# A change to a kernel

A Trainium2 kernel in Tile for eight cores. Each change is traced through the code before it is run; then its result is given, and at the end why.

## The inputs

From the reference program:

~~~python
D_MODEL = 1024
BATCH = 1
SEQ = 512
DEPTH = 1
N_META = 16
NORM_EPS = 1e-6
ATT_HEADS = 8
ATT_QK_DIM = 64
ATT_V_DIM = 2 * ATT_QK_DIM
ATT_QK_WIDTH = ATT_HEADS * 2 * ATT_QK_DIM
ATT_WIDTH = ATT_HEADS * ATT_V_DIM
Q_BLOCK = 128
DN_HEADS = 8
DN_K_DIM = 128
DN_V_DIM = 128
DN_KEY_WIDTH = DN_HEADS * DN_K_DIM
DN_WIDTH = DN_HEADS * DN_V_DIM
DN_CONV = 4
DN_CONV_CH = 2 * DN_KEY_WIDTH + DN_WIDTH
DN_CHUNK = 64
IN_SIZES = (ATT_QK_WIDTH, ATT_QK_WIDTH, ATT_WIDTH, ATT_WIDTH,
            DN_KEY_WIDTH, DN_KEY_WIDTH, DN_WIDTH, DN_WIDTH, DN_HEADS, DN_HEADS,
            D_MODEL, D_MODEL)
IN_DIM = sum(IN_SIZES)
kernel_name = 'hybrid_diffattn_gdn_block'
_drawn_inputs = setup_float32
def setup_float32(seed: int = 0) -> dict:
    key = jax.random.key(0)
    ks = jax.random.split(key, 20)
    nrm = jax.random.normal
    dt = jnp.exp(jax.random.uniform(ks[8], (DEPTH, DN_HEADS)) * (math.log(0.1) - math.log(0.001))
                 + math.log(0.001))
    return {
        'x': nrm(ks[0], (BATCH, SEQ, D_MODEL), jnp.float32),
        'meta_tokens': nrm(ks[1], (N_META, D_MODEL), jnp.float32),
        'norm_w': 1.0 + 0.02 * nrm(ks[2], (DEPTH, D_MODEL), jnp.float32),
        'w_in': nrm(ks[3], (DEPTH, D_MODEL, IN_DIM), jnp.float32) * D_MODEL ** -0.5,
        'lambda_q1': 0.1 * nrm(ks[4], (DEPTH, ATT_QK_DIM), jnp.float32),
        'lambda_k1': 0.1 * nrm(ks[5], (DEPTH, ATT_QK_DIM), jnp.float32),
        'lambda_q2': 0.1 * nrm(ks[6], (DEPTH, ATT_QK_DIM), jnp.float32),
        'lambda_k2': 0.1 * nrm(ks[7], (DEPTH, ATT_QK_DIM), jnp.float32),
        'attn_norm_w': 1.0 + 0.02 * nrm(ks[9], (DEPTH, ATT_V_DIM), jnp.float32),
        'conv_w': nrm(ks[10], (DEPTH, DN_CONV, DN_CONV_CH), jnp.float32) * DN_CONV ** -0.5,
        'a_log': jnp.log(jax.random.uniform(ks[11], (DEPTH, DN_HEADS), jnp.float32, 1.0, 16.0)),
        'dt_bias': dt + jnp.log(-jnp.expm1(-dt)),
        'dn_norm_w': 1.0 + 0.02 * nrm(ks[12], (DEPTH, DN_V_DIM), jnp.float32),
        'w_branch_attn': nrm(ks[13], (DEPTH, ATT_WIDTH, D_MODEL), jnp.float32) * ATT_WIDTH ** -0.5,
        'w_branch_delta': nrm(ks[14], (DEPTH, DN_WIDTH, D_MODEL), jnp.float32) * DN_WIDTH ** -0.5,
        'w_out': nrm(ks[15], (DEPTH, D_MODEL, D_MODEL), jnp.float32) * D_MODEL ** -0.5,
        'final_norm_w': 1.0 + 0.02 * nrm(ks[16], (D_MODEL,), jnp.float32),
    }
def setup_float32(seed=0):
    import zlib
    import numpy as np
    out = dict(_drawn_inputs(seed))
    spreads = {}
    factors = {'norm_w': 3.842,
     'lambda_k1': 7.321,
     'lambda_q2': 7.785,
     'lambda_k2': 2.936,
     'attn_norm_w': 8.0,
     'dn_norm_w': 8.0,
     'final_norm_w': 2.856}
    for name, (base, spread) in spreads.items():
        noise = np.random.default_rng([zlib.crc32(name.encode()), seed]).standard_normal(out[name].shape)
        drawn = base * np.exp(spread * noise) if base else spread * noise
        out[name] = __import__('jax').numpy.asarray(drawn.astype(out[name].dtype))
    for name, factor in factors.items():
        out[name] = (out[name] * factor).astype(out[name].dtype)
    return out
def setup_inputs():
    return {k: jnp.asarray(v).astype(jnp.bfloat16) for k, v in setup_float32(0).items()}
~~~

## The kernel

This version passes the check below. Parts that the changes do not touch are left out, as marked.

~~~python
import contextlib
import numpy as np
import ml_dtypes
from concourse import mybir
import concourse.bass as bass
A = mybir.AluOpType
AF = mybir.ActivationFunctionType
BF = mybir.dt.bfloat16
F32 = mybir.dt.float32
I32 = mybir.dt.int32
X = mybir.AxisListType.X
GROUPS = [list(range(8))]
OFF = dict(aq=0, ak=1024, av=2048, az=3072, dq=4096, dk=5120, dv=6144, dz=7168, ga=8208, gd=9232)
def input_shard_spec():
    return {}
def _consts():
    r = np.arange(128)
    p, c = r[:, None], r[None, :]
    q, d = p % 32, np.arange(32)[None, :]
    parts = dict(
        U=(p <= c),
        L=(p > c),
        ones=np.ones((128, 128)),
        pair=(p % 32 == c % 32),
        negm=np.where(c > p, -1e30, 0.0),
        i32=(q == d),
        u32=(q <= d),
        tok=(c[:, 0:5] < 4) | (p < 16),
        Lb=(p > c) & (p // 32 == c // 32),
        m8=(q // 8 == d // 8) & (q < d),
        l8=(q // 16 == d // 16) & (q % 16 < 8) & (d % 16 >= 8),
        l16=(q < 16) & (d >= 16),
    )
    cols, at, arrs = 0, {}, []
    for k, v in parts.items():
        v = np.broadcast_to(v, (128, v.shape[1])).astype(np.float32)
        at[k] = (cols, cols + v.shape[1])
        cols += v.shape[1]
        arrs.append(v)
    cb = np.concatenate(arrs, 1).astype(ml_dtypes.bfloat16)
    ident = (p == c).astype(ml_dtypes.bfloat16)
    return ident, cb, at
ORDER = """
56 0 47 167 54 48 -512 51 308 1 52 -512 363 53 55 49 -512 50 -512 -512 -320 65 93 66 59 60 61 62 63 64 -160 57 -64
73 74 58 67 68 92 69 70 -128 91 -128 95 71 81 82 75 76 77 78 72 79 119 80 -96 89 94 90 83 84 85 116 86 87 88 97
-512 118 -512 125 120 -512 111 126 112 -512 98 -384 121 113 135 114 127 136 128 99 122 96 129 123 137 124 100 115
143 144 138 184 102 183 145 130 146 117 147 148 139 131 185 479 140 478 480 101 141 132 481 133 134 149 202 -256
482 150 483 142 107 153 151 152 292 182 294 108 154 296 168 298 347 300 175 104 -64 169 170 187 186 171 172 110 188
176 177 173 178 179 103 189 484 174 486 180 488 490 190 109 225 492 494 181 -128 227 496 105 498 191 485 226 487
500 489 228 106 229 230 231 491 192 -128 232 502 193 233 324 503 194 325 195 504 196 505 197 198 506 203 507 234
199 208 155 508 200 210 509 213 201 206 212 493 207 495 510 497 209 499 -192 211 235 156 501 -192 204 511 302 304
205 306 217 218 219 220 236 221 222 566 157 567 223 569 237 570 349 568 351 353 355 571 357 359 361 241 572 214 309
573 215 240 238 574 293 239 295 161 297 242 216 299 575 301 243 303 576 364 305 610 599 611 348 159 350 612 352 354
356 358 224 360 362 -192 323 244 371 162 -192 307 577 246 245 613 316 614 -192 247 615 158 -192 317 249 248 616 617
618 619 318 319 620 320 600 621 601 602 321 622 -512 250 160 623 -512 322 251 -352 625 252 310 311 312 683 624 313
-192 626 253 314 -192 557 627 372 254 603 373 628 374 315 -192 604 255 629 630 -256 378 256 257 375 379 380 644 381
376 258 -192 382 383 384 259 385 554 512 377 555 386 260 556 -192 270 326 261 265 327 328 271 266 329 262 513 514
515 267 516 517 263 558 330 518 519 272 520 268 521 522 523 331 524 273 525 526 527 559 528 332 274 275 264 529 530
560 531 333 532 276 533 534 561 535 269 536 277 537 538 562 539 540 334 541 278 280 -192 587 279 281 343 563 335
565 336 337 564 338 344 578 284 339 282 345 -192 588 285 542 340 543 590 346 283 589 -192 341 286 -192 288 342 287
-192 391 392 544 289 591 365 366 393 402 290 394 -192 367 291 368 433 403 369 434 592 406 407 408 409 435 370 410
436 593 396 387 437 595 438 439 594 596 440 388 395 404 597 411 598 441 412 389 413 414 579 405 545 546 547 415 605
606 442 418 419 548 549 550 580 551 420 390 552 397 443 398 416 631 399 581 400 -64 430 431 417 582 432 421 553 632
633 401 607 583 422 584 445 608 444 585 446 609 447 586 448 449 659 450 660 423 451 424 452 661 425 695 453 427 426
428 645 646 647 429 648 696 454 649 634 635 684 697 685 455 163 457 698 164 458 686 166 165 459 699 687 460 650 461
700 688 462 636 463 456 651 464 701 637 662 663 -64 638 465 639 652 664 653 640 654 466 641 655 656 665 689 642 702
657 703 467 643 704 468 658 469 690 705 470 666 691 667 692 471 693 472 473 694 668 474 -512 475 -512 -512 476 -288
669 477 670 -256 706 671 707 672 708 709 710 711 712 713 673 714 674 675 716 676 677 678 679 680 -512 681 -512 -512
715 -512 682 -320 718 717 730 719 720 -448 731 721 -512 -512 722 732 723 -512 -288 733 724 734 725 735 736 737 729
728 727 726 739 738 740 741
"""
class View:
    def __init__(self, root, pr, idx, build, whole=False):
        self.root, self.pr, self.idx, self.build, self.whole = root, pr, idx, build, whole
    def __getitem__(self, key):
        key = key if isinstance(key, tuple) else (key,)
# ... lines 77 to 84 left out
        for k in rest:
            if not isinstance(k, (int, slice)):
                whole, k = True, slice(0, 1)
            nk.append(k)
        idx = self.idx[(slice(None),) + tuple(nk)]
        return View(self.root, pr, idx, lambda: self.build()[key], whole)
    def _chain(self, idx, name, *a, **k):
        return View(self.root, self.pr, idx, lambda: getattr(self.build(), name)(*a, **k), self.whole)
    def rearrange(self, pat, **k):
        l, r = pat.split("->")
        if "(" in r:
            idx = self.idx.reshape(1, -1)
        else:
            idx = self.idx.reshape(1, k["a"], -1)
        return self._chain(idx, "rearrange", pat, **k)
    def unsqueeze(self, d):
        return self._chain(np.expand_dims(self.idx, d), "unsqueeze", d)
    def to_broadcast(self, shape):
        return self._chain(np.broadcast_to(self.idx, [1] + list(shape[1:])), "to_broadcast", shape)
    def bitcast(self, dt):
        return self._chain(self.idx, "bitcast", dt)
    @property
    def n(self):
        return int(np.prod(self.idx.shape[1:]))
class Root:
    def __init__(self, shape, dt, psum=None, tile=None, alloc=None):
        self.shape, self.dt, self.psum, self.tile, self.alloc = shape, dt, psum, tile, alloc
        self.size = int(np.prod(shape[1:]))
        self.acc, self.ops = [], []
        self.mates, self.slot = [], None
    def real(self):
        if self.tile is None:
            self.tile = self.alloc()
        return self.tile
    def __getitem__(self, key):
        v = View(self, (0, self.shape[0]), np.arange(self.size).reshape([1] + list(self.shape[1:])), lambda: self.real()[:])
        return v if isinstance(key, slice) and key == slice(None) else v[key]
class Op:
    __slots__ = ("i", "name", "eng", "fn", "cost", "lat", "deps", "succ", "prio", "start", "end", "roots", "bonus", "mode", "cols")
class Plan:
    LAT = {"PE": 0.19, "DVE": 0.14, "ACT": 0.14, "POOL": 0.16, "EXT": 0.0, "COL": 0.0}
    def __init__(self):
        self.ops = []
        self.bufs = {}
        self.grp = None
    def psum(self, pool, tag, bufs):
        self.bufs[tag] = bufs
        def alloc(shape, dt=F32, name=None):
            nm = name or "p" + tag
            return Root(shape, dt, tag, None, lambda: pool.tile(shape, dt, name=nm, tag=tag))
        return alloc
    @contextlib.contextmanager
    def group(self):
        self.grp = []
        yield
        g, self.grp = self.grp, None
        def fn():
            for x in g:
                x[0]()
        total = (sum(x[1][0] for x in g) + 0.02, g[0][1][1], sum(x[1][2] for x in g))
        self.add("PE", fn, total, [v for x in g for v in x[2]], [v for x in g for v in x[3]])
    def add(self, eng, fn, cost, reads, writes, lat=None, bonus=0.0):
        if self.grp is not None and eng == "PE":
            self.grp.append((fn, cost, reads, writes))
            return None
        o = Op()
        o.i, o.eng, o.fn, o.bonus = len(self.ops), eng, fn, bonus
        o.cost, o.mode, o.cols = cost if isinstance(cost, tuple) else (cost, None, 0.0)
        o.lat = self.LAT[eng] if lat is None else lat
        o.deps, o.succ, o.start, o.end, o.roots = {}, [], None, None, []
        for views, wr in ((reads, False), (writes, True)):
            for v in views:
                r = v.root
                if r.psum:
                    m = None
                elif v.whole:
                    m = np.ones(r.size, bool)
                else:
                    m = np.zeros(r.size, bool)
                    m[v.idx.ravel()] = True
                for (j, w2, pr2, m2) in r.acc:
                    if j == o.i or j in o.deps:
                        continue
                    if r.psum:
                        o.deps[j] = 1
                    elif (wr or w2) and pr2[0] < v.pr[1] and v.pr[0] < pr2[1] and (m2 & m).any():
                        o.deps[j] = 1
                r.acc.append((o.i, wr, v.pr, m))
                if r.psum and r not in o.roots:
                    o.roots.append(r)
                    r.ops.append(o)
        for j in o.deps:
            self.ops[j].succ.append(o.i)
        self.ops.append(o)
        return o
    def ready(self, view, t):
        o = self.add("EXT", None, 0.0, [], [view], 0.0)
        o.start, o.end = t, t
class Eng:
    def __init__(self, plan, name, real):
        self._p, self._n, self._r = plan, name, real
    def __getattr__(self, m):
        def call(*a, bonus=0.0, **k):
            views = [x for x in list(a) + list(k.values()) if isinstance(x, View)]
            outs = [k[x] for x in ("out", "accum_out") if isinstance(k.get(x), View)]
            if a and isinstance(a[0], View) and "out" not in k:
                outs.append(a[0])
            reads = [v for v in views if all(v is not o for o in outs)]
            def fn():
                f = lambda x: x.build() if isinstance(x, View) else x
                getattr(self._r, m)(*[f(x) for x in a], **{n: f(x) for n, x in k.items()})
            self._p.add(self._n, fn, self.cost(m, outs[0], reads, k), reads, outs, bonus=bonus)
        return call
    def cost(self, m, out, reads, k):
        n = out.n
        ps = any(v.root.psum for v in reads + [out])
        f32 = any(v.root.dt != BF for v in reads + [out] if v.n > 8)
        if self._n == "PE":
            rows = reads[0].pr[1] - reads[0].pr[0]
            m = out.pr[1] - out.pr[0]
            w = n * rows / 128
            r32 = lambda v: 32 if v <= 32 else 64 if v <= 64 else 128
            mode = (r32(rows), r32(m))
            if mode != (128, 128) and k.get("tile_position") is not None:
                return (max(n * 0.00052, 0.026) * (0.25 if m == 32 and k["tile_position"][0] in (0, k["tile_position"][1]) else 1.0), mode, w)
            return (max(0.027, (4 if reads[0].root.dt == F32 else 1) * n * 0.00051 + 0.003), mode, w)
        if self._n == "ACT":
            extra = sum(isinstance(k.get(x), View) for x in ("scale", "bias", "accum_out"))
            return 0.05 + 0.00084 * n + (0.04 if not ps else 0.0) + 0.093 * min(extra, 1)
        if self._n == "POOL":
# ... lines 215 to 232 left out
def kernel(tc, ins, outs):
    nc = tc.nc
    plan = Plan()
    V, S, G, T = (Eng(plan, n, e) for n, e in (("DVE", nc.vector), ("ACT", nc.scalar), ("POOL", nc.gpsimd), ("PE", nc.tensor)))
    mm = T.matmul
# ... lines 238 to 241 left out
    with (
        tc.sbuf_pool(name="sb", bufs=1) as sb,
        tc.psum_pool(name="pg", bufs=2) as pg,
        tc.psum_pool(name="ph", bufs=2) as ph,
        tc.psum_pool(name="pa", bufs=1) as pa,
        tc.psum_pool(name="psc", bufs=3) as psc,
    ):
        P, H = plan.psum(pg, "g", 2), plan.psum(ph, "h", 2)
        J, Z = plan.psum(pa, "a", 1), plan.psum(psc, "s", 3)
        uniq = [0]
        def W(shape, dt, name):
            uniq[0] += 1
            return Root(shape, dt, None, sb.tile(shape, dt, name=f"{name}_{uniq[0]}"))
        hpow = W([128, 2, 8], F32, "hpow")
        V.memset(hpow[:, 0, :], -0.5)
        V.memset(hpow[:, 1, :], 0.5)
        def rsqrt(dst, src, w, up=0):
            G.tensor_tensor(out=dst, in0=src, in1=hpow[:, up, 0:w], op=A.pow)
        def load(q, view, src, t):
            q.dma_start(out=view.build(), in_=src)
            plan.ready(view, t)
        SY, GP = nc.sync, nc.gpsimd
        xt = W([128, 5, 1024], BF, "xt")
        ident = W([128, 128], BF, "ident")
        sm, sm2, smn = (W([128, 128], BF, n) for n in ("sm", "sm2", "smn"))
# ... lines 267 to 270 left out
        lamv = W([128, 4, 64], BF, "lamv")
        nc.vector.memset(sm[:].build(), 0.0)
        nc.vector.memset(sm2[:].build(), 0.0)
        nc.vector.memset(smn[:].build(), 0.0)
        for i in range(4):
            load(SY, xt[:, i, :], x[0, i * 128:(i + 1) * 128, :], (3.1, 3.9, 4.7, 5.5)[i])
        load(nc.scalar, ident[:], id_d[:], 2.4)
        load(nc.scalar, smn[0:8, :], ins["norm_w"][0].rearrange("(a b) -> a b", b=128), 3.8)
        load(nc.scalar, xt[0:16, 4, :], ins["meta_tokens"][:, :], 4.0)
        pid = SY.partition_id()
        pid_g = GP.partition_id()
        for s, o in enumerate((1024, 0, 2048)):
            load(GP, sm[4 * s:4 * s + 4, :], ins["conv_w"][0][:, bass.ds(pid_g * 128 + o, 128)], 6.3)
        wt = {}
        def wload(n, t):
            wt[n] = W([128, 8, 128], BF, "w_" + n)
            load(SY, wt[n][:], wv[:, :, bass.ds(pid * 128 + OFF[n], 128)], t)
        wload("dk", 7.0)
        for i in range(2):
            load(SY, wdo[:, :, i:i + 1], wv[:, :, bass.ds(pid + (8200, 8192)[i], 1)], 7.6)
        load(SY, sc[:, 0:1], ins["a_log"][0][bass.ds(pid, 1)].partition_broadcast(128), 8.6)
        load(SY, sc[:, 1:2], ins["dt_bias"][0][bass.ds(pid, 1)].partition_broadcast(128), 8.7)
        load(SY, cb[:], cb_d[:], 9.4)
        wload("dv", 10.8)
# ... lines 295 to 302 left out
        for q in range(4):
            load(SY, xres[32 * q:32 * q + 32, :, :], x[0].rearrange("(h t) c -> t h c", h=2)[bass.ds(pid * 32, 32), :, 256 * q:256 * q + 256], 24.0)
            load(SY, fnw[32 * q:32 * q + 32, :], ins["final_norm_w"][256 * q:256 * q + 256].partition_broadcast(32), 24.0)
        for i, (n, src) in enumerate((("ba", "w_branch_attn"), ("bd", "w_branch_delta"), ("wo", "w_out"))):
            wt[n] = W([128, 8, 1024], BF, "w_" + n)
            for c in range(2):
                load(SY, wt[n][:, :, 512 * c:512 * c + 512], ins[src][0].rearrange("(k p) c -> p k c", p=128)[:, :, 512 * c:512 * c + 512], 28.0 + 6.4 * i + 3.2 * c)
        C = {k: cb[:, a:b] for k, (a, b) in at.items()}
        C["ident"] = ident[:]
        def pidx(n):
            return (128, tcols(n)) if n < 4 else (16, slice(0, 16))
        def proj(name, alloc, src=None, order=range(8)):
            p = alloc([128, 512])
            order = list(order)
            for k in order:
                mm(p[:], lhsT=wt[name][:, k, :], rhs=(src or hnT)[:, k, 16:528], start=k == order[0], stop=k == order[-1])
            return p
        def proj2(name, alloc, order=range(8)):
            ps, order = [alloc([128, 264]) for _ in range(2)], list(order)
            for k in order:
                for h in range(2):
                    mm(ps[h][:], lhsT=wt[name][:, k, :], rhs=hnT[:, k, 264 * h:264 * h + 264], start=k == order[0], stop=k == order[-1])
            return ps
        def tcols(t):
            return slice(16 + 128 * t, 144 + 128 * t) if t < 4 else slice(0, 128)
        def toks(v, t):
            return v[:, tcols(t)]
        def bc(m):
            return C[m].unsqueeze(1).to_broadcast([128, 5, 32])
        def flat(v):
            return v.rearrange("p a b -> p (a b)")
# ... lines 334 to 337 left out
        def filler(n):
            nc.tensor.matmul(pw[:, 0:n].build(), lhsT=wz[:, 0:128].build(), rhs=wz[:, 0:n].build(), start=True, stop=True)
        one1, lnj = W([128, 1], F32, "one1"), W([128, 1], F32, "lnj")
        V.memset(one1[:], 1.0)
        S.activation(out=lnj[:], in_=one1[:], func=AF.Exp, bonus=100.0)
# ... lines 343 to 357 left out
        for t in range(4):
            for k in range(8):
                T.transpose(pA[k // 2][:, k % 2, t * 128:(t + 1) * 128], xt[:, t, k * 128:(k + 1) * 128], C["ident"])
        with plan.group():
          for k in range(8):
            T.transpose(pM[:, k, :], xt[0:16, 4, k * 128:(k + 1) * 128], ident[0:16, 0:16])
        rstd = W([128, 5], F32, "rstd")
        rhl, rl = W([128, 2, 5], BF, "rhl"), W([128, 5], F32, "rl")
        sq = [W([128, 1024], BF, "sq") for _ in range(3)]
        for t in (4, 0, 1, 2, 3):
            n = 128 if t < 4 else 16
            if t in (1, 4):
                V.scalar_tensor_tensor(out=sq[0][0:n, :], in0=xt[0:n, t, :], scalar=1.0, in1=xt[0:n, t, :], op0=A.mult, op1=A.mult, accum_out=ss[0:n, t:t + 1])
            else:
                S.activation(out=sq[2 - (t == 2)][0:n, :], in_=xt[0:n, t, :], func=AF.Square, accum_out=ss[0:n, t:t + 1])
        p = P([128, 32])
        mm(p[:], lhsT=sm[:], rhs=ident[:, 0:32], start=True, stop=True)
# ... lines 375 to 378 left out
        for k in (0, 2, 1, 3, 4, 6, 5, 7):
            src = pA[k // 2][:, k % 2, :]
            if k in (2, 3, 6, 7):
                S.activation(out=hnT[:, k, 16:528], in_=src, func=AF.Copy, scale=nw[:, k:k + 1])
            else:
                V.tensor_scalar(out=hnT[:, k, 16:528], in0=src, scalar1=nw[:, k:k + 1], scalar2=None, op0=A.mult)
        V.tensor_tensor(out=hnT[:, :, 0:16], in0=pM[:], in1=nw[:, 0:8].unsqueeze(2).to_broadcast([128, 8, 16]), op=A.mult)
        for cs in (slice(0, 2), slice(2, 3), slice(3, 5)):
            V.tensor_scalar(out=ss[:, cs], in0=ss[:, cs], scalar1=1024e-6, scalar2=None, op0=A.add)
            rsqrt(rstd[:, cs], ss[:, cs], cs.stop - cs.start)
            V.tensor_copy(out=rhl[:, 0, cs], in_=rstd[:, cs])
# ... lines 390 to 392 left out
        for k in order:
            with plan.group():
                if k == order[0]:
                    mm(flat(pdd[:]), lhsT=wz[:, 0:128], rhs=wz[:, 0:10], start=True, stop=False)
# ... lines 397 to 406 left out
        S.copy(out=rbc[:, 16:528], in_=pr[:])
        S.copy(out=rbc[:, 0:16], in_=prm[:])
# ... lines 409 to 419 left out
        def conv(s, n, p, alloc):
            pad, c = W([128, 532], BF, "pad_" + n), W([128, 528], BF, "c_" + n)
            V.memset(pad[:, 0:3], 0.0)
            for h in range(2):
                hs = slice(264 * h, 264 * h + 264)
                V.tensor_tensor(out=pad[:, 3 + 264 * h:267 + 264 * h], in0=p[h][:], in1=rbc[:, hs], op=A.mult)
                q, th = alloc([128, 264]), ths[(2 * s + h) % 3]
                for t in range(4):
                    mm(q[:], lhsT=diag[:, 4 * s + t, :], rhs=pad[:, t + 264 * h:264 + t + 264 * h], start=t == 0, stop=t == 3)
                S.activation(out=th[:], in_=q[:], func=AF.Tanh, scale=0.5)
                V.scalar_tensor_tensor(out=c[:, hs], in0=th[:], scalar=1.0, in1=q[:], op0=A.add, op1=A.mult)
            return c
        kT = conv(0, "dk", p_dk, P)
        V.tensor_tensor(out=dd[:], in0=pdd[:], in1=rstd[:].unsqueeze(2).to_broadcast([128, 5, 2]), op=A.mult)
        ea = W([128, 1], F32, "ea")
        S.activation(out=ea[:], in_=sc[:, 0:1], func=AF.Exp)
# ... lines 436 to 438 left out
        z2 = W([128, 2, 5], F32, "z2")
        V.tensor_scalar(out=z2[:, 0, :], in0=dd[:, :, 0], scalar1=dtb[:, 0:1], scalar2=None, op0=A.add)
        V.tensor_scalar(out=z2[:, 1, :], in0=dd[:, :, 1], scalar1=-1.0, scalar2=None, op0=A.mult)
        u, y, sp = (W([128, 2, 5], F32, n) for n in ("sp_u", "sp_y", "sp"))
        t2 = W([128, 2, 5], F32, "sp_t")
        V.scalar_tensor_tensor(out=t2[:], in0=z2[:], scalar=-1.0, in1=z2[:], op0=A.mult, op1=A.max)
        S.activation(out=u[:], in_=t2[:], func=AF.Exp, scale=-1.0)
        V.tensor_scalar(out=y[:], in0=u[:], scalar1=0.11463, scalar2=-0.40840, op0=A.mult, op1=A.add)
        V.tensor_tensor(out=y[:], in0=y[:], in1=u[:], op=A.mult)
        V.scalar_tensor_tensor(out=y[:], in0=y[:], scalar=0.98745, in1=u[:], op0=A.add, op1=A.mult)
        S.activation(out=t2[:], in_=y[:], func=AF.Exp, scale=-1.0)
        V.scalar_tensor_tensor(out=t2[:], in0=u[:], scalar=1.0, in1=t2[:], op0=A.add, op1=A.mult)
        V.scalar_tensor_tensor(out=y[:], in0=t2[:], scalar=-1.0, in1=y[:], op0=A.add, op1=A.add)
        V.scalar_tensor_tensor(out=sp[:], in0=z2[:], scalar=0.0, in1=y[:], op0=A.max, op1=A.add)
        g, beta = W([128, 5], F32, "g"), W([128, 5], F32, "beta")
        V.scalar_tensor_tensor(out=g[:], in0=sp[:, 0, :], scalar=nea[:, 0:1], in1=C["tok"], op0=A.mult, op1=A.mult)
        S.activation(out=beta[:], in_=sp[:, 1, :], func=AF.Exp, scale=-1.0)
# ... lines 456 to 464 left out
        S.activation(out=Ec[:], in_=p[:], func=AF.Exp)
# ... lines 466 to 472 left out
        E = W([128, 4, 128], BF, "E")
        S.activation(out=E[:].rearrange("p a b -> p (a b)"), in_=p[:], func=AF.Exp)
# ... lines 475 to 479 left out
        S.activation(out=ex[:], in_=p[:], func=AF.Exp)
# ... lines 481 to 487 left out
        for n in range(5):
            mm(p[:, n:n + 1], lhsT=toks(sqk, n), rhs=C["ones"][:, 0:1], start=True, stop=True)
        V.tensor_scalar(out=ks[:], in0=p[:], scalar1=4e-6, scalar2=None, op0=A.add)
        b, bk, vr_s = W([128, 5], F32, "b"), W([128, 5], F32, "bk"), W([128, 5], F32, "vr_s")
        V.reciprocal(out=b[:], in_=ks[:])
        V.tensor_tensor(out=b[:], in0=b[:], in1=beta[:], op=A.mult)
        pc = P([128, 5, 32])
        with plan.group():
            for n in range(5):
                for q in range(4):
                    o = 16 + 128 * n + 32 * q if n < 4 else 0
                    mm(pc[32 * q:32 * q + 32, n, :], lhsT=kT[:, o:o + 32], rhs=kT[:, o:o + 32], start=True, stop=True, tile_position=(0, 32 * q))
        def cp(name):
            return W([128, 5, 32], BF, name)
        def tmm(*items):
            with plan.group():
                for pt, lhs, r in items:
                    for n in range(5):
                        for q in range(4):
                            qs = slice(32 * q, 32 * q + 32)
                            mm(pt[qs, n, :], lhsT=lhs[qs, n, :], rhs=r[qs, n, :], start=True, stop=True, tile_position=(32 * q, 32 * q))
        N, M, PN, PM = cp("N"), cp("M"), cp("PN"), cp("PM")
# ... lines 510 to 523 left out
        S.copy(out=M2[:], in_=p1[:])
# ... lines 525 to 527 left out
        S.copy(out=NM4[:], in_=p0[:])
        V.tensor_tensor(out=P2[:, 0], in0=PN[:], in1=p1[:, 0], op=A.add)
        V.tensor_tensor(out=P2[:, 1], in0=PM[:], in1=p1[:, 1], op=A.add)
        p0 = P([128, 2, 5, 32])
        tmm((p0[:, 0], P2[:, 1], NM4[:, 0]), (p0[:, 1], P2[:, 0], NM4[:, 1]))
        YT = W([128, 2, 5, 32], BF, "YT8")
        V.tensor_tensor(out=YT[:], in0=P2[:], in1=p0[:], op=A.add)
        Yc, Tc = YT[:, 0], YT[:, 1]
        for lev, Cu in ((8, C8), (16, C16)):
            pq = P([128, 5, 32])
            tmm((pq, Cu, Tc))
            R = cp(f"R{lev}")
# ... lines 540 to 554 left out
        NA = W([128, 4, 2, 128], BF, "NA")
# ... lines 556 to 563 left out
        for bsz, pairs in ((32, (0, 64)), (64, (0,))):
            Qt = W([128, 4, bsz], BF, f"Qt{bsz}")
            for o in pairs:
                lo, hi = slice(o, o + bsz), slice(o + bsz, o + 2 * bsz)
                pq = P([128, 4, bsz])
                with plan.group():
                    for n in range(4):
                        mm(pq[hi, n, :], lhsT=NA[lo, n, 0, hi], rhs=Tl[lo, n, lo], start=True, stop=True, tile_position=(o, o + bsz))
# ... lines 572 to 575 left out
            for o in pairs:
                lo, hi = slice(o, o + bsz), slice(o + bsz, o + 2 * bsz)
                if bsz == 32 and o == 0:
                    pt = P([128, 4, bsz])
                    with plan.group():
                        for n in range(4):
                            mm(pt[hi, n, :], lhsT=Y[hi, n, hi], rhs=Qt[hi, n, :], start=True, stop=True, tile_position=(o + bsz, o + bsz))
                    S.mul(out=Tl[hi, :, lo], in_=pt[hi], mul=-1.0)
                py = P([128, 4, bsz])
                with plan.group():
                    for n in range(4):
                        mm(py[lo, n, :], lhsT=Qt[hi, n, :], rhs=Y[hi, n, hi], start=True, stop=True, tile_position=(o + bsz, o))
# ... lines 588 to 599 left out
        def tb(a):
            return a.unsqueeze(2).to_broadcast([128, 4, 128])
# ... lines 602 to 612 left out
        V.tensor_scalar(out=kd_m[:], in0=pm[:, 0, :], scalar1=bk[:, 4:5], scalar2=None, op0=A.mult)
        V.tensor_scalar(out=rhs_m[:], in0=pm[:, 1, :], scalar1=vr_s[:, 4:5], scalar2=None, op0=A.mult)
        qT = conv(1, "dq", proj2("dq", H), H)
        p = H([128, 512])
        for n in range(4):
            for i in range(2):
                mm(p[:, 128 * n:128 * n + 128], lhsT=gh[:, i, n:n + 1].to_broadcast([128, 128]), rhs=C["U"], start=i == 0, stop=i == 1)
        egb = W([128, 512], BF, "egb")
        S.activation(out=egb[:], in_=p[:], func=AF.Exp)
        for h in range(2):
            p = H([128, 2, 128])
            for j in range(2):
                cs = tcols(2 * h + j)
                mm(p[:, j, :], lhsT=kT[:, cs], rhs=qT[:, cs], start=True, stop=True)
            for j in range(2):
                n = 2 * h + j
                V.scalar_tensor_tensor(out=NA[:, n, 1, :], in0=p[:, j, :], scalar=b[:, n:n + 1], in1=Ex[:, n, :], op0=A.mult, op1=A.mult)
        qe, sqq = W([128, 512], BF, "qe"), W([128, 512], BF, "sqq")
        G.tensor_tensor(out=qe[:], in0=qT[:, 16:528], in1=egb[:], op=A.mult)
        G.tensor_tensor(out=sqq[:], in0=qT[:, 16:528], in1=qT[:, 16:528], op=A.mult)
        pq = H([128, 4])
        for n in range(4):
            mm(pq[:, n:n + 1], lhsT=sqq[:, n * 128:n * 128 + 128], rhs=C["ones"][:, 0:1], start=True, stop=True)
        epq = W([128, 4], F32, "epq")
        V.tensor_scalar(out=epq[:], in0=pq[:], scalar1=1.28e-4, scalar2=5.12e-10, op0=A.mult, op1=A.add)
        p = P([128, 128])
        mm(p[:], lhsT=Ym[:], rhs=rhs_m[:], start=True, stop=True)
        xs_m = W([128, 128], BF, "xs_m")
        V.tensor_copy(out=xs_m[:], in_=p[:])
        St = W([128, 4, 128], BF, "St")
        p = P([128, 128])
        mm(p[:], lhsT=kd_m[:], rhs=xs_m[:], start=True, stop=True)
        V.tensor_copy(out=St[:, 0, :], in_=p[:])
        xk, xv = W([128, 4, 128], BF, "xk"), W([128, 4, 128], BF, "xv")
        p0, p1 = P([128, 4, 128]), P([128, 4, 128])
        for n in range(4):
            mm(p0[:, n, :], lhsT=Y[:, n, :], rhs=rhs[:, n, 1, :], start=True, stop=True)
        S.copy(out=xk[:], in_=p0[:])
        for n in range(4):
            mm(p1[:, n, :], lhsT=Y[:, n, :], rhs=rhs[:, n, 0, :], start=True, stop=True)
        V.tensor_copy(out=xv[:], in_=p1[:])
        An, Qe = W([128, 3, 128], BF, "An"), W([128, 512], BF, "Qe")
        p = P([128, 128])
        mm(p[:], lhsT=xk[:, 0, :], rhs=kd[:, 0, :], start=True, stop=True)
        S.mul(out=An[:, 0, :], in_=p[:], mul=-1.0)
        p = P([128, 2, 128])
        for n in (1, 2):
            mm(p[:, n - 1, :], lhsT=xk[:, n, :], rhs=kd[:, n, :], start=True, stop=True)
        S.mul(out=An[:, 1:3, :], in_=p[:], mul=-1.0)
        for n in range(3):
            p = P([128, 128])
            with plan.group():
                mm(p[:], lhsT=kd[:, n, :], rhs=xv[:, n, :], start=True, stop=False)
                mm(p[:], lhsT=An[:, n, :], rhs=St[:, n, :], start=False, stop=True)
            V.scalar_tensor_tensor(out=St[:, n + 1, :], in0=St[:, n, :], scalar=ex[:, 2, n:n + 1], in1=p[:], op0=A.mult, op1=A.add)
        for h in range(2):
            p = H([128, 256])
            for j in range(2):
                n = 2 * h + j
                mm(p[:, j * 128:(j + 1) * 128], lhsT=xk[:, n, :], rhs=NA[:, n, 1, :], start=True, stop=True)
            V.tensor_tensor(out=Qe[:, 256 * h:256 * h + 256], in0=qe[:, 256 * h:256 * h + 256], in1=p[:], op=A.subtract)
        dests, cell = [], []
        def exchange(dst, src, cost, **pat):
            n = len(dests)
            dests.append(dst)
            def fn():
                cc, d = cell[0], dst.build()
                inc = cc.remote_dma_broadcast_einops(d, src.build(), remote_sem=cc.sems[n], **pat)
                cc.wait_inc(cc.sems[n], inc, acquire=[d])
            plan.add("COL", fn, cost, [src], [dst], lat=1.35)
        def gather(dst, src, cost):
            exchange(dst, src, cost, repeat="R p f -> S p R f")
        zg, sg = {}, {}
        for n in ("az", "dz"):
            p = proj(n, H, hn2)
            th, z, tz = W([128, 512], BF, "thz"), W([128, 512], BF, "zz"), W([128, 512], BF, "tz")
            S.activation(out=th[:], in_=p[:], func=AF.Tanh, scale=0.5)
            S.copy(out=z[:], in_=p[:])
            zg[n] = W([128, 512], BF, "zg_" + n)
            G.tensor_tensor(out=tz[:], in0=th[:], in1=z[:], op=A.mult)
            G.tensor_tensor(out=zg[n][:], in0=tz[:], in1=z[:], op=A.add)
        gs, gr = (W([128, 8, 128], BF, n) for n in ("gs", "gr"))
        for i, n in enumerate(("ga", "gd")):
            p = proj(n, H, hn2)
            for h in range(2):
                S.activation(out=gs[:, :, 64 * i + 32 * h:64 * i + 32 * h + 32], in_=p[:, 256 * h:256 * h + 256].rearrange("p (a b) -> p a b", a=8), func=AF.Tanh, scale=0.5)
        exchange(gr[:], gs[:], 0.75, rearrange="R p S f -> S p R f")
        def blocks(out, name, rhs):
            for r in range(8):
                with plan.group():
                    for k in range(8):
                        mm(out(r), lhsT=wt[name][:, k, 128 * r:128 * r + 128], rhs=rhs(k), start=k == 0, stop=k == 7)
        def head_norm(po, ssn, eps, n0, n1, og, zg, ws, alloc):
            w = n1 - n0
            m2, r = W([128, w], F32, "m2"), W([128, w], F32, "hr")
            V.scalar_tensor_tensor(out=m2[:], in0=ssn, scalar=1.0 / 128, in1=eps, op0=A.mult, op1=A.add)
            rsqrt(r[:], m2[:], w)
            on = W([128, w, 128], BF, "on")
            V.tensor_tensor(out=on[:], in0=po, in1=r[:].unsqueeze(2).to_broadcast([128, w, 128]), op=A.mult)
            pt = alloc([128, w * 128], BF)
            for j in range(w):
                T.transpose(pt[:, 128 * j:128 * j + 128], on[:, j, :], C["ident"])
            V.scalar_tensor_tensor(out=og, in0=pt[:], scalar=ws[:, 0:1], in1=zg[:, n0 * 128:n1 * 128], op0=A.mult, op1=A.mult)
        lp = W([128, 2, 64], F32, "lp")
        V.tensor_tensor(out=lp[:, 0, :], in0=lamv[:, 0, :], in1=lamv[:, 1, :], op=A.mult)
        V.tensor_tensor(out=lp[:, 1, :], in0=lamv[:, 2, :], in1=lamv[:, 3, :], op=A.mult)
        lsum, lexp, nlam = W([128, 2], F32, "lsum"), W([128, 2], F32, "lexp"), W([128, 1], F32, "nlam")
        V.reduce_sum(out=lsum[:], in_=lp[:], axis=X)
        S.activation(out=lexp[:], in_=lsum[:], func=AF.Exp)
        V.tensor_tensor(out=nlam[:], in0=lexp[:, 1:2], in1=lexp[:, 0:1], op=A.subtract)
        V.tensor_scalar(out=nlam[:], in0=nlam[:], scalar1=-0.2, scalar2=None, op0=A.add)
        akT = W([128, 528], BF, "akT")
        p = proj2("ak", Z)
        for h in range(2):
            hs = slice(264 * h, 264 * h + 264)
            V.tensor_tensor(out=akT[:, hs], in0=p[h][:], in1=rbc[:, hs], op=A.mult)
        p = proj("aq", Z)
        for m in range(2):
            ms = slice(64 * m, 64 * m + 64)
            V.tensor_tensor(out=aqz[ms, m, :], in0=p[ms], in1=rbc[ms, 16:528], op=A.mult)
        va = W([128, 4, 128], BF, "va")
        p = Z([128, 4, 128])
        for t in range(4):
            for k in range(8):
                mm(p[:, t, :], lhsT=hn2[:, k, pidx(t)[1]], rhs=wt["av"][:, k, :], start=k == 0, stop=k == 7)
        S.copy(out=va[:], in_=p[:])
        pm = Z([128, 128])
        for k in range(8):
            mm(pm[:], lhsT=toks(hn2[:, k, :], 4), rhs=wt["av"][:, k, :], start=k == 0, stop=k == 7)
        S.copy(out=va_m[0:16], in_=pm[0:16])
        o_a = W([128, 4, 128], F32, "o_a")
        prs = [[W([128, 528], BF, f"pr{m}") for m in range(2)] for _ in range(2)]
        pds = [W([128, 528], BF, "pd") for _ in range(2)]
        ssa, s0s = W([128, 4], F32, "ssa"), W([128, 4], F32, "s0s")
        def scores(i):
            kx = 128 * (i + 1)
            K = kx + 16
            K1 = min(K, 512)
            qs = slice(i * 128, i * 128 + 128)
            mx, nb, rs, rc = (W([128, 2], F32, a) for a in ("mx", "nb", "rs", "rc"))
            sps = []
            for m in range(2):
                s = Z([128, 512])
                for q in sps:
                    q.mates.append(s)
                    s.mates.append(q)
                mm(s[:, 0:K1], lhsT=aqz[:, m, qs], rhs=akT[:, 0:K1], start=True, stop=False)
                mm(s[:, K - 128:K1], lhsT=C["ident"], rhs=C["negm"][:, 0:K1 - K + 128], start=False, stop=True)
                V.reduce_max(out=mx[:, m:m + 1], in_=s[:, 0:K1], axis=X)
                sps.append(s)
            s2 = None
            if i == 3:
# ... lines 765 to 774 left out
            for m in range(2):
                e = prs[i % 2][m]
                S.activation(out=e[:, 0:K1], in_=sps[m][:, 0:K1], func=AF.Exp, scale=0.125, bias=nb[:, m:m + 1], accum_out=rs[:, m:m + 1])
                if i == 3:
                    S.activation(out=e[:, 512:528], in_=s2[:, m, :], func=AF.Exp, scale=0.125, bias=nb[:, m:m + 1], accum_out=rs2[:, m:m + 1])
                pb.append(e)
            if i == 3:
                V.tensor_tensor(out=rs[:], in0=rs[:], in1=rs2[:], op=A.add)
            V.reciprocal(out=rc[:, 1:2], in_=rs[:, 1:2])
            V.scalar_tensor_tensor(out=rc[:, 0:1], in0=rc[:, 1:2], scalar=nlam[:, 0:1], in1=rs[:, 0:1], op0=A.mult, op1=A.mult)
            V.scalar_tensor_tensor(out=s0s[:, i:i + 1], in0=rs[:, 0:1], scalar=1e-6, in1=rs[:, 0:1], op0=A.mult, op1=A.mult)
            return pb, rc
        def values(i, pb, rc):
            kx = 128 * (i + 1)
            K = kx + 16
            pd = pds[i % 2]
            V.scalar_tensor_tensor(out=pd[:, 0:K], in0=pb[1][:, 0:K], scalar=rc[:, 0:1], in1=pb[0][:, 0:K], op0=A.mult, op1=A.add)
            pt = Z([128, 5, 128], BF)
            for t in range(i + 1):
                T.transpose(pt[:, t, :], pd[:, tcols(t)], C["ident"])
            T.transpose(pt[:, 4, :], pd[:, 0:128], C["ident"])
            pT = W([128, 5, 128], BF, "pT")
            S.copy(out=pT[:, 0:i + 1, :], in_=pt[:, 0:i + 1, :])
            S.copy(out=pT[:, 4, :], in_=pt[:, 4, :])
            po = Z([128, 128])
            for t in range(i + 1):
                mm(po[:], lhsT=pT[:, t, :], rhs=va[:, t, :], start=t == 0, stop=False)
            mm(po[:], lhsT=pT[:, 4, :], rhs=va_m[:], start=False, stop=True)
            S.copy(out=o_a[:, i, :], in_=po[:])
            S.activation(out=sq[i % 2][:, 0:128], in_=o_a[:, i, :], func=AF.Square, accum_out=ssa[:, i:i + 1])
        nxt = scores(0)
        for i in range(4):
            cur = nxt
            if i < 3:
                nxt = scores(i + 1)
            values(i, *cur)
        def send(dst, src):
            exchange(dst, src.rearrange("p (a b) -> p a b", a=8), 0.25, rearrange="R p S f -> S p R f")
        ev_a, mg = W([128, 2, 8, 32], BF, "ev_a"), W([128, 2, 8, 32], F32, "mg")
        for h in range(2):
            oga = W([128, 256], BF, "oga")
            head_norm(o_a[:, 2 * h:2 * h + 2, :], ssa[:, 2 * h:2 * h + 2], s0s[:, 2 * h:2 * h + 2], 2 * h, 2 * h + 2, oga[:], zg["az"], wa_s, H)
            send(ev_a[:, h, :, :], oga[:])
        p = H([128, 8, 2, 32])
        blocks(lambda r: p[:, r, :, :], "ba", lambda k: ev_a[:, :, k, :])
        for h in range(2):
            V.scalar_tensor_tensor(out=mg[:, h, :, :], in0=gr[:, :, 32 * h:32 * h + 32], scalar=1.0, in1=p[:, :, h, :], op0=A.add, op1=A.mult)
        pairf = W([128, 128], F32, "pairf")
        G.tensor_copy(out=pairf[:], in_=C["pair"])
        ssd = W([128, 4], F32, "ssd")
        ev_d = W([128, 2, 8, 32], BF, "ev_d")
        for h in range(2):
            po = P([128, 2, 128])
            for j in range(2):
                n = 2 * h + j
                cs = slice(n * 128, n * 128 + 128)
                with plan.group():
                    mm(po[:, j, :], lhsT=NA[:, n, 1, :], rhs=xv[:, n, :], start=True, stop=False)
                    mm(po[:, j, :], lhsT=Qe[:, cs], rhs=St[:, n, :], start=False, stop=True)
            for j in range(2):
                n = 2 * h + j
                S.activation(out=sq[2][:, 128 * n:128 * n + 128], in_=po[:, j, :], func=AF.Square, accum_out=ssd[:, n:n + 1])
            ogh = W([128, 256], BF, "ogh")
            head_norm(po[:], ssd[:, 2 * h:2 * h + 2], epq[:, 2 * h:2 * h + 2], 2 * h, 2 * h + 2, ogh[:], zg["dz"], wd_s, H)
            send(ev_d[:, h, :, :], ogh[:])
        m_alls = []
        p = H([128, 8, 2, 32])
        blocks(lambda r: p[:, r, :, :], "bd", lambda k: ev_d[:, :, k, :])
        for h in range(2):
            md, mT = W([128, 8, 32], F32, "md"), W([128, 8, 32], BF, "mT")
            V.scalar_tensor_tensor(out=md[:], in0=gr[:, :, 64 + 32 * h:96 + 32 * h], scalar=1.0, in1=p[:, :, h, :], op0=A.add, op1=A.mult)
            V.tensor_tensor(out=mT[:], in0=mg[:, h, :, :], in1=md[:], op=A.add)
            m_alls.append(mT)
        for h in range(2):
            p = P([128, 256])
            with plan.group():
              for r in range(8):
                for q in range(4):
                    mm(p[32 * q:32 * q + 32, :], lhsT=m_alls[h][:, r, :], rhs=wt["wo"][:, r, 256 * q:256 * q + 256], start=r == 0, stop=r == 7, tile_position=(0, 32 * q))
            hf = W([128, 256], F32, "hf")
            V.scalar_tensor_tensor(out=hf[:], in0=p[:], scalar=0.5, in1=xres[:, h, :], op0=A.mult, op1=A.add)
            fs, fv, fr = W([128, 1], F32, "fs"), W([128, 1], F32, "fv"), W([128, 1], F32, "fr")
            S.activation(out=sq[2][:, 512 + 256 * h:768 + 256 * h], in_=hf[:], func=AF.Square, accum_out=fs[:])
            p = P([128, 1])
            mm(p[:], lhsT=pairf[:], rhs=fs[:], start=True, stop=True)
            V.tensor_scalar(out=fv[:], in0=p[:], scalar1=1.0 / 1024, scalar2=1e-6, op0=A.mult, op1=A.add)
            rsqrt(fr[:], fv[:], 1)
            fin, fall = W([128, 256], BF, "fin"), W([128, 8, 256], BF, "fall")
            V.scalar_tensor_tensor(out=fin[:], in0=hf[:], scalar=fr[:, 0:1], in1=fnw[:], op0=A.mult, op1=A.mult)
            gather(fall[:], fin[:], 1.5)
            ov = out[0].rearrange("(h r t) (q d) -> h q t r d", h=2, r=8, q=4)[h]
            for q in range(4):
                def store(q=q, fall=fall, ov=ov):
                    (nc.sync if q % 2 else nc.scalar).dma_start(out=ov[q], in_=fall[32 * q:32 * q + 32].build())
                plan.add("COL", store, 0.4, [fall[32 * q:32 * q + 32]], [])
        ENG = mybir.EngineType
        with (
            tc.manual_schedule(engines={ENG.PE, ENG.DVE, ENG.Activation, ENG.Pool}),
            tc.collective(replica_groups=GROUPS, shared_outs=[d.build() for d in dests], sems=len(dests)) as cc,
        ):
            cell.append(cc)
            for i in map(int, ORDER.split()):
                if i < 0:
                    filler(-i)
                else:
                    plan.ops[i].fn()
~~~

## The check

Each version is built for the chip and then run in the instruction-level simulator with its race detector on. The run must end, and the outputs must be finite and agree with the reference within bounds. A version can fail by a data race, a semaphore race, a deadlock, NaN or inf, wrong values, a read of memory that it has not written, or a refusal by the build. The simulator fills memory that was never written with NaN and refuses most reads of bytes that still belong to an earlier tile. Tile gives a tile its slot at its first write; tiles of one tag take their slots in the order in which the code first writes them, while other ready work may be reordered; a deadlock over slots is found when the kernel is built. The race detector takes semaphore waits and drains, with what follows from them, as order. Queue order serves between TensorE's matmuls and transposes, except in the row-tile case below; on another engine it does not order a compute instruction's write after an earlier compute instruction's read, whatever the distance. It also counts as data races, when nothing orders them, two engines on one PSUM bank and 32-partition quadrant, reads included; two matmuls from different row tiles of one tiling mode into one bank and quadrant; and two Pool instructions in which different Q7 cores both read or both write the same 16 partitions, the cores being counted from each operand's start partition. A wait on an engine's compute instruction covers its earlier compute instructions. Most reads of SBUF or PSUM bytes last written under another tensor's name are refused, padding included.

## Change 1, to the kernel above

~~~diff
--- before.py
+++ after.py
@@ -3,6 +3,7 @@
 import ml_dtypes
 from concourse import mybir
 import concourse.bass as bass
+from concourse.libnrt import PhysicalAddress, get_dma_mask_from_physical, logical_to_physical_core_id
 A = mybir.AluOpType
 AF = mybir.ActivationFunctionType
 BF = mybir.dt.bfloat16
@@ -680,8 +681,24 @@
                 inc = cc.remote_dma_broadcast_einops(d, src.build(), remote_sem=cc.sems[n], **pat)
                 cc.wait_inc(cc.sems[n], inc, acquire=[d])
             plan.add("COL", fn, cost, [src], [dst], lat=1.35)
-        def gather(dst, src, cost):
-            exchange(dst, src, cost, repeat="R p f -> S p R f")
+        def collect(dst, src):
+            n = len(dests)
+            dests.append(dst)
+            def fn():
+                cc, d, v = cell[0], dst.build(), src.build()
+                phys = lambda r: logical_to_physical_core_id(r)
+                for arm in tc.SwitchCoreId([mybir.EngineType.Pool], n=128):
+                    rank = arm.logical % 8
+                    base = arm.logical - rank
+                    to = PhysicalAddress.from_phys(phys(base))
+                    cc.remote_dma(
+                        d[:, rank, :], v, remote_sem=cc.sems[n], pid=to.pnc, routing_id=to.rid,
+                        dma_engine_mask=get_dma_mask_from_physical(arm.pa.phys, to.phys),
+                    )
+                    if rank == 0:
+                        inc = sum(bin(get_dma_mask_from_physical(phys(base + r), to.phys)).count("1") for r in range(8))
+                        cc.wait_inc(cc.sems[n], inc, acquire=[d])
+            plan.add("COL", fn, 0.3, [src], [dst], lat=1.35)
         zg, sg = {}, {}
         for n in ("az", "dz"):
             p = proj(n, H, hn2)
@@ -861,7 +878,7 @@
             rsqrt(fr[:], fv[:], 1)
             fin, fall = W([128, 256], BF, "fin"), W([128, 8, 256], BF, "fall")
             V.scalar_tensor_tensor(out=fin[:], in0=hf[:], scalar=fr[:, 0:1], in1=fnw[:], op0=A.mult, op1=A.mult)
-            gather(fall[:], fin[:], 1.5)
+            collect(fall[:], fin[:])
             ov = out[0].rearrange("(h r t) (q d) -> h q t r d", h=2, r=8, q=4)[h]
             for q in range(4):
                 def store(q=q, fall=fall, ov=ov):
~~~

### Trace

1. The diff, hunk by hunk.
- Import hunk: adds `PhysicalAddress`, `get_dma_mask_from_physical` and `logical_to_physical_core_id`. No buffer is touched.
- Exchange hunk: `gather` goes and `collect` comes. It appends `dst` to `dests` (one semaphore `cc.sems[n]`), then runs a Pool switch of 128 arms, each with one `cc.remote_dma` into `d[:, rank, :]`. `cc.wait_inc` appears only under `if rank == 0:`.
- Tail hunk: `gather(fall[:], fin[:], 1.5)` becomes `collect(fall[:], fin[:])`, run once for h=0 and once for h=1. `fin` is [128,256] BF and `fall` is [128,8,256] BF.

2. Names and semaphore indices. `exchange` still serves `gr` (n=0), two `ev_a` sends (1, 2) and two `ev_d` sends (3, 4). The two `collect` calls take n=5 and n=6, so `len(dests)` is 7, as before. `dests.append(dst)` runs while the plan is being built, before `shared_outs=[d.build() for d in dests]`, and `sems=len(dests)` therefore still covers index 6. No other user of `gather` is printed; both its calls came from the loop that was edited. This is consistent.

3. Plan order. `collect` adds one op on "COL", and `gather` through `exchange` also added one "COL" op. Op numbers in `ORDER` therefore do not shift. The list ends with `... 739 738 740 741`, and the stores remain four per half. The changed cost 0.3 only feeds planning; the emission order is the fixed list.

4. Shapes. `d[:, rank, :]` is [128,256], and `v` is the built `fin`, [128,256], both BF. For rank 0 the slice is columns 0 to 255 of the row of 2048, for rank 3 columns 768 to 1023, and for rank 7 columns 1792 to 2047. The eight slices are disjoint and fill `fall` on the core that receives. All operands lie in SBUF, so no PSUM restriction arises. The earlier pattern `"R p f -> S p R f"` put source rank R at axis R of every destination S, so the layout in a receiver is unchanged.

5. Destinations, by hand. With `arm.logical = 0`: rank 0, base 0, `to` is core 0, slice 0. With `arm.logical = 3`: rank 3, base 0, `to` is core 0, slice 3. With `arm.logical = 7`: rank 7, base 0, `to` is core 0, slice 7. Arms 8 to 127 do the same for their own base; only arms 0 to 7 matter for `GROUPS = [list(range(8))]`. Every arm names `to = PhysicalAddress.from_phys(phys(base))`. So core 0 receives eight slices, and cores 1 to 7 receive none. The removed pattern had an S axis on its destination: each of the eight cores received all eight sources.

6. Semaphore count. Question: can the wait on core 0 pass early? Eight remote DMAs reach `cc.sems[n]` on core 0. `inc` sums the population counts of the eight masks for `phys(base + r)` to `to.phys`, r from 0 to 7, which are the same masks that the arms pass as `dma_engine_mask`. The Trainium skill's page "DMA: Bandwidth & Descriptors" says that each participating engine posts one increment after its data and that only the full count means that everything landed. If a remote DMA counts one per engine in the mask, the sum is the full count. The builder's own unit for `remote_dma` is not printed, so this stays open and decides nothing here. Halves h=0 and h=1 use sems 5 and 6, so neither can fill the other's count.

7. Readers of `fall`. The lines are `(nc.sync if q % 2 else nc.scalar).dma_start(out=ov[q], in_=fall[32 * q:32 * q + 32].build())`, for q = 0, 1, 2, 3. No branch on the core id surrounds them; `partition_id` is not used in them, and they are outside the switch. Every core therefore issues them: q=0 reads partitions 0 to 31 over all eight slices, q=3 reads partitions 96 to 127.

8. Question: on core 3, who writes those bytes before the store? Search for writers of `fall`: it is created by `fall = W([128, 8, 256], BF, "fall")`, which calls `sb.tile` with a unique name and writes nothing. There is no memset of it, and no `load` into it. The only op that names it in the write list is `collect`'s, `plan.add("COL", fn, 0.3, [src], [dst], lat=1.35)`. On core 3 that op sends local `fin` to slice 3 of core 0's `fall`. Local `fall` is not touched, even in slice 3, because the destination core is `to`, not the sender.

9. Could the acquire supply the bytes? `acquire=[d]` stands under `rank == 0`, and it orders readers after arriving data; it stores nothing. On core 3 the arm contains no wait, so the switch ends after the send is issued and the stores become free to run. They do not hang: nothing on that path waits for increments that never come. The omission therefore shows as a read, not as a deadlock.

10. Could an earlier tile lend its bytes? The pool has `bufs=1`, and `W` adds a number to each name, giving `fall` for h=0 and for h=1 separate tags and slots. No printed line lets another tile share that slot. On cores 1 to 7 the 8 x 256 BF elements per partition, 4096 bytes, are memory that was never written, in both halves.

11. Value of the stored data. The simulator fills such memory with NaN, so the stores on cores 1 to 7 carry NaN to `out`, or are refused at the read. On core 0 the stored data would be the right result, provided that step 6's count holds.

12. Remaining place: the source. `fin` is written by `V.scalar_tensor_tensor` on the Vector engine and listed as `[src]` for the op; it has its own slot per half and no later writer, so no write can overtake the remote read. Each half also has its own `fall`, so h=1 arrivals cannot land over h=0 data being stored.

13. Space and engine load. `fall` keeps its size and nothing is allocated. The sends are issued from Pool; the Pool op just before in the chain is the `pow` of `rsqrt`, whose result reaches `fin` through the Vector engine, and that dependency is tracked through `fr`.

14. Weighing. The certain fault is met on every schedule: on cores 1 to 7 the four unconditional stores per half read `fall`, which only core 0 now receives. It would escape only if the outputs and reads of the other seven cores went unexamined, which the check's wording does not suggest. The count in step 6 is a possible fault on core 0 and ranks below. Between the read of unwritten memory and the NaN that it delivers, the read comes first. The forecast is a failure by a read of never-written memory, with NaN in the output as its nearest alternative face.

Verdict before the run: it reads memory that it has not written, or goes out of bounds (chance of passing: 13 in 100).

### Result

The version read memory that it had not written, or went out of bounds.

~~~text
concourse.bass_interp.WorkerFailure: Worker process crashed during simulation: 2 (exit code 1), 3 (exit code 1), 4 (exit code 1), 5 (exit code 1), 6 (exit code 1), 7 (exit code 1), 8 (exit code 1)
Worker 2 raised RuntimeError: Attempt to read data for sbuf tensor fall_196_356 (id: 201) accessed memory that's uninitialized
(The other workers' errors are in this exception's `raised`, and on stderr.)
~~~

## Trying a fix

Steps 7, 8 and 10 found this: `fall_196_356` is a `fall` that only core 0 receives, and workers 2 to 8, likely cores 1 to 7, all crash reading theirs. Receiving on one core is the change's aim, so the four unguarded stores per half need its core test.

~~~diff
--- before.py
+++ after.py
@@ -883,5 +883,7 @@
             for q in range(4):
                 def store(q=q, fall=fall, ov=ov):
-                    (nc.sync if q % 2 else nc.scalar).dma_start(out=ov[q], in_=fall[32 * q:32 * q + 32].build())
+                    for arm in tc.SwitchCoreId([mybir.EngineType.Pool], n=128):
+                        if arm.logical % 8 == 0:
+                            nc.gpsimd.dma_start(out=ov[q], in_=fall[32 * q:32 * q + 32].build())
                 plan.add("COL", store, 0.4, [fall[32 * q:32 * q + 32]], [])
         ENG = mybir.EngineType
~~~

Only logical cores divisible by 8 now read `fall`, and there the announced count still precedes the read. Operation numbers stay as `ORDER` expects. Eight more switches go onto Pool; core 0 may wait there for peers, but their sends for that half need nothing later from it. The main risk is that `out` of cores 1 to 7, now unwritten, is compared too; the next is a build refusal of a DMA inside an arm. Chance of passing: 66 in 100.

The patched version passed the check.

The run confirms that a core test on the four stores per half closes the refused read, and that a DMA inside a switch arm builds. It was not run on a chip. The patch cures the fault. Leaving `out` of cores 1 to 7 unwritten passed, so likely only core 0's output is compared. The patch gives up the split of the stores over the `nc.sync` and `nc.scalar` queues: all eight are now issued from Pool.

## Why change 1 failed

The deciding rules come from the check, which refuses a read of unwritten memory, and from how the collective counts: a join pads the other arms up to the largest announced count, and a padded count carries no bytes. In the first kernel, `repeat="R p f -> S p R f"` filled every core's `fall`. On a chip (not run) the failing version would store leftover bytes on the seven other cores, while core 0's result is untouched.

The trace in hindsight. Steps 5, 7 and 8 decided it: core 0 as sole destination, unconditional stores, and no other writer of `fall`.

Step 9 is false where it says that "the stores become free to run" once the send is issued, because core 3's arm contains no wait. The stores come after the join, so on cores 1 to 7 they wait for the largest count over the arms, which the join pads there. The padding meets that wait, so step 9 is right that nothing hangs, and it brings no data, so the outcome is the same.

Step 6's doubt about the unit of `inc` is settled for the simulator only: the patched version keeps `collect` unchanged and passes. Step 11's alternative is settled by the message: the read was refused, before NaN reached an output. Step 14 allowed for an escape only if the other seven cores' outputs and reads both went unexamined. The reads were examined; the outputs likely are not, since the patched version passes without writing them.

To carry over. When a collective that filled a buffer on every core is narrowed to one receiver, check each unguarded reader of that buffer on the cores that no longer receive, since a padded semaphore count brings no data.
